# A change to a kernel

A Trainium2 kernel in Tile. Each change is traced through the code before it is run; then its result is given, and at the end why.

## The inputs

From the reference program:

~~~python
D_MODEL = 1024
BATCH = 1
SEQ = 512
DEPTH = 2
DEC_BATCH = 8
DEC_SEQ = 4
PAST_LEN = 4096
PAGE_SIZE = 128
N_BRANCH = 4
MIX_W = D_MODEL // N_BRANCH
POOL_WINDOWS = (2, 4, 8, 16)
POOL_GROUPS = len(POOL_WINDOWS)
POOL_GW = MIX_W // POOL_GROUPS
POOL_PAST = max(POOL_WINDOWS) - 1
RET_HEADS = 4
RET_DK = MIX_W // RET_HEADS
RET_DV = MIX_W // RET_HEADS
RET_CHUNK = 128
ROPE_BASE = 10000.0
SC_WIDTH = 3
RWKV_HEADS = 4
RWKV_HD = MIX_W // RWKV_HEADS
LORA_W = 64
LORA_A = 64
LORA_G = 128
RWKV_COLS = 3 * MIX_W + LORA_W + LORA_A + LORA_G
D_FF = 2816
FFN_WIDTH = 3
NORM_EPS = 1e-6
GN_EPS = 1e-6
RWKV_LN_EPS = 64e-5
L2_EPS = 1e-12
COL_POOL = 0
COL_RET = COL_POOL + MIX_W
COL_SC = COL_RET + 4 * MIX_W
COL_RWKV = COL_SC + 3 * MIX_W
COL_GATE = COL_RWKV + RWKV_COLS
IN_COLS = COL_GATE + N_BRANCH * D_MODEL
kernel_name = 'hybrid_pool_ret_sconv_rwkv7_step'
~~~

The reference program's inputs, by name, type and shape:

~~~text
x_prompt: float32 [1, 512, 1024]
x_sample: float32 [8, 4, 1024]
c_prompt: float32 [1, 1024]
c_sample: float32 [8, 1024]
state_pool: float32 [2, 8, 15, 256]
state_ret: float32 [2, 8, 4, 64, 64]
state_sconv: float32 [2, 8, 2, 256]
state_shift: float32 [2, 8, 1024]
state_wkv: float32 [2, 8, 4, 64, 64]
state_ffn: float32 [2, 8, 2, 5632]
w_ada: float32 [2, 1024, 6144]
b_ada: float32 [2, 6144]
norm1_g: float32 [2, 1024]
norm2_g: float32 [2, 1024]
w_in: float32 [2, 1024, 7168]
pool_w: float32 [2, 4, 64, 64]
pool_scale: float32 [2, 256]
sc_w: float32 [2, 3, 256]
rw_mu: float32 [2, 1024]
rw_w0: float32 [2, 256]
rw_w_lora: float32 [2, 64, 256]
rw_a0: float32 [2, 256]
rw_a_lora: float32 [2, 64, 256]
rw_g_lora: float32 [2, 128, 256]
rw_k_k: float32 [2, 256]
rw_k_a: float32 [2, 256]
rw_r_k: float32 [2, 4, 64]
rw_ln_g: float32 [2, 256]
rw_ln_b: float32 [2, 256]
w_br: float32 [2, 4, 256, 1024]
w_out: float32 [2, 1024, 1024]
w_up: float32 [2, 1024, 5632]
ffn_w: float32 [2, 3, 5632]
w_down: float32 [2, 2816, 1024]
final_g: float32 [1024]
~~~

## The kernel

This version passes the check below. Parts that the changes do not touch are left out, as marked.

~~~python
import math
from contextlib import ExitStack
import numpy as np
import concourse.bass as bass
import concourse.tile as tile
from concourse import mybir
from concourse._compat import with_exitstack
F32 = mybir.dt.float32
F32R = mybir.dt.float32r
AF = mybir.ActivationFunctionType
ALU = mybir.AluOpType
MUL, ADD, SUB, MAX = ALU.mult, ALU.add, ALU.subtract, ALU.max
D = 1024
SEQ = 512
NB = 8
DT = 4
TOK = SEQ + NB * DT
HALF = TOK // 2
PAST_LEN = 4096
D_FF = 2816
NU = 138
KAPPA = -math.exp(-0.5)
RW_UNITS = [22, 23, 18, 19, 16, 17, 20, 21]
SC_UNITS = [10, 14, 12, 11, 15, 13]
PO_UNITS = [0, 1]
RET_UNITS = [2, 4, 6, 8, 3, 5, 7, 9]
FFN_PARTS = [(0, 8), (8, 12), (12, 18), (18, 22)]
C_IDENT, C_ONES, C_BONES, C_TRI, C_TRS, C_MSK, C_MSS, C_RETM, C_RETS, C_MST, C_BM, C_INVC, C_INVW, C_G512, C_G4, C_STK = (
    0, 128, 256, 416, 672, 736, 800, 864, 992, 1024, 1056, 1064, 1094, 1096, 1098, 384)
NCST = 1100
P_G1, P_G2, P_BADA, P_PSC, P_SCW, P_MU, P_A0, P_KK, P_KA, P_RK, P_LNG, P_LNB, P_FFW, P_FG = (
    0, 8, 16, 64, 66, 72, 80, 82, 84, 86, 88, 90, 92, 224)
NPAR = 232
@with_exitstack
def tile_hybrid_step(ctx: ExitStack, tc: tile.TileContext, io: dict):
    nc = tc.nc
    V, S, G, PE = nc.vector, nc.scalar, nc.gpsimd, nc.tensor
    L = io["wst"].shape[0]
    cnt = [0]
    def nm(s):
        cnt[0] += 1
        return f"{s}_{cnt[0]}"
    base = ctx.enter_context(tc.tile_pool(name="base", bufs=1))
    parp = ctx.enter_context(tc.tile_pool(name="parp", bufs=2))
    t4p = ctx.enter_context(tc.tile_pool(name="t4p", bufs=13))
    zrp = ctx.enter_context(tc.tile_pool(name="zrp", bufs=10))
    wp = ctx.enter_context(tc.tile_pool(name="wp", bufs=4))
    drp = ctx.enter_context(tc.tile_pool(name="drp", bufs=2, space=bass.MemoryType.DRAM))
    psd = ctx.enter_context(tc.tile_pool(name="psd", bufs=3, space=bass.MemoryType.PSUM))
    psm = ctx.enter_context(tc.tile_pool(name="psm", bufs=5, space=bass.MemoryType.PSUM))
    def T4(dt=F32, w=(4, TOK)):
        return t4p.tile([128, *w], dt, tag="t4", name=nm("t4"))
    def ZR(n=562, dt=F32):
        return zrp.tile([128, n], dt, tag="zr", name=nm("zr"))
    def PM():
        return psm.tile([128, 512], F32, tag="m", name=nm("pm"))
    def PD():
        return psd.tile([128, 512], F32, tag="d", name=nm("pd"))
    def smp(ap):
        return ap.rearrange("p (b t) -> p b t", t=DT)
    sc = base.tile([128, 8, 32], F32, name="sc")
    S.dma_start(sc, io["ct"])
    cst = base.tile([128, NCST], F32, name="cst")
    S.dma_start(cst[:, 0:C_TRI], io["cst"][:, 0:C_TRI])
    ident = cst[:, C_IDENT:C_IDENT + 128]
    ones = cst[:, C_ONES:C_ONES + 128]
    bones = cst[:, C_BONES:C_BONES + 128]
    eps = base.tile([128, 4], F32, name="eps")
    V.memset(eps[:, 0:1], 1e-6 * 2.0 ** -20)
    V.memset(eps[:, 3:4], 1e-6)
    V.memset(eps[:, 1:2], 64e-5)
    V.memset(eps[:, 2:3], 0.0)
    EPS6, EPSL, ZERO = eps[:, 3:4], eps[:, 1:2], eps[:, 2:3]
    pars = []
    for l in range(L):
        pars.append(parp.tile([128, NPAR], F32, tag="par", name=nm("par")))
    S.dma_start(pars[0], io["par"][0])
    wloaded = {}
    extra_pools = {}
    def load_unit(l, u):
        raw = wp.tile([128, 1024], F32, tag="raw", name=nm("raw"), bufs=3)
        nc.sync.dma_start(raw, io["wst"][l, u])
        dst = extra_pools.get((l, u))
        if dst is None:
            hi = wp.tile([128, 1024], F32R, tag="whi", name=nm("whi"))
            lo = wp.tile([128, 1024], F32R, tag="wlo", name=nm("wlo"))
        else:
            hi, lo = dst()
        S.copy(hi, raw)
        V.tensor_tensor(out=lo, in0=raw, in1=hi, op=SUB)
        wloaded[(l, u)] = (hi, lo)
    order = [(l, u) for l in range(L) for u in range(NU)]
    wpos = [0]
    def prefetch(l, u, ahead):
        while wpos[0] < len(order) and wpos[0] <= l * NU + u + ahead:
            load_unit(*order[wpos[0]])
            wpos[0] += 1
    def getw(l, u, ahead=3):
        prefetch(l, u, ahead)
        return wloaded[(l, u)]
    def mm3(ps, w, s, x, first, last):
        hi, lo = w
        a, b = hi[:, s * 128:(s + 1) * 128], lo[:, s * 128:(s + 1) * 128]
        xh, xl = x
        PE.matmul(ps, lhsT=a, rhs=xh, start=first, stop=False)
        PE.matmul(ps, lhsT=a, rhs=xl, start=False, stop=False)
        PE.matmul(ps, lhsT=b, rhs=xh, start=False, stop=last)
    HS = [(0, HALF), (HALF, TOK)]
    def unit(w, s0, xs, half):
        ps = PD()
        c0, c1 = HS[half]
        n = len(xs)
        for k, (xh, xl) in enumerate(xs):
            mm3(ps[:, :HALF], w, s0 + k, (xh[:, c0:c1], xl[:, c0:c1]), k == 0, k == n - 1)
        return ps
    sgc = ZR(256)
    S.activation(sgc, sc.rearrange("p k j -> p (k j)"), AF.Sigmoid)
    V.tensor_tensor(out=sc.rearrange("p k j -> p (k j)"), in0=sc.rearrange("p k j -> p (k j)"), in1=sgc, op=MUL)
    mods = [parp.tile([128, 48, 9], F32, tag="mod", name=nm("mod")) for _ in range(L)]
    scl = [parp.tile([128, 2, 8, 9], F32, tag="scl", name=nm("scl")) for _ in range(L)]
    def scales(l, secs, ks):
        m = mods[l].rearrange("p (s k) j -> p s k j", k=8)
        for i, (q, pg) in enumerate(((1, P_G1), (4, P_G2))):
            if q in secs:
                V.scalar_tensor_tensor(
                    out=scl[l][:, i, ks, :], in0=m[:, q, ks, :], scalar=1.0,
                    in1=pars[l][:, pg:pg + 8][:, ks].unsqueeze(2).broadcast_to([128, ks.stop - ks.start, 9]), op0=ADD, op1=MUL)
    def ada_first(k):
        ps = PM()
        raw, sb = raws[k], sbs[:, 256 * k:256 * k + 256]
# ... lines 131 to 147 left out
    def ada(l, sec, ns, load):
        W = 256 * ns
# ... lines 150 to 162 left out
        for q in range(2 * ns):
            PE.transpose(pt[:, q * 128:(q + 1) * 128], sb[:, q * 128:(q + 1) * 128], ident)
        V.tensor_tensor(
            out=mods[l][:, 8 * sec:8 * sec + 8 * ns, :].rearrange("p (n q) j -> p n q j", q=2 * ns),
# ... lines 167 to 171 left out
    def ada_load(l, sec, ns):
        def f(k):
            if ns == 1:
                t = wp.tile([128, 1024], F32, tag="raw", name=nm("raw"), bufs=3)
            else:
                t = T4(w=(2176,))[:, 0:2048]
            nc.sync.dma_start(t.rearrange("p (s n) -> p s n", s=ns), io["wada"][l, sec:sec + ns, k].rearrange("s p n -> p s n"))
            return t
        return f
    def ada_all(l, secs, ns):
        for q in secs[::ns]:
            yield from ada(l, q, ns, ada_load(l, q, ns))
    def adv(g, n=1):
        for _ in range(n):
            if next(g, StopIteration) is StopIteration:
                return
    bg, ticks = [], [0]
    def tick():
        ticks[0] += 1
        for every, first, g in bg:
            if ticks[0] >= first and ticks[0] % every == 0:
                adv(g)
    def xk(xt, k):
        return xt[k // 4][:, k % 4, :]
    def sum_sq(acc, x):
        sq = ZR(x.shape[1])
        S.activation(sq, x, AF.Square)
        if acc is None:
            return sq
        V.tensor_tensor(out=acc, in0=acc, in1=sq, op=ADD)
        return acc
    def rstd_of(accs):
# ... lines 204 to 213 left out
        for h in range(len(accs)):
            d = rt if h == 0 else ZR(HALF)
            V.tensor_tensor(out=d[0:n, 0:HALF].rearrange("p (i t) -> p i t", i=4),
                            in0=ident[0:n, 0:n].unsqueeze(1).broadcast_to([n, 4, n]),
                            in1=r[:, 4 * h:4 * h + 4].unsqueeze(2).broadcast_to([n, 4, n]), op=MUL)
            ps = PM()
# ... lines 220 to 222 left out
    def modulate(u, k, half, sA, shA, hh):
        c0, c1 = HS[half]
        npc = HALF if half == 0 else SEQ - HALF
        S.activation(u[:, :npc], u[:, :npc], AF.Identity, bias=shA[:, k, 0:1], scale=sA[:, k, 0:1])
        if half == 1:
            us = smp(u[:, npc:HALF])
            V.tensor_tensor(out=us, in0=us, in1=sA[:, k, 1:9].unsqueeze(2).broadcast_to([128, NB, DT]), op=MUL)
            V.tensor_tensor(out=us, in0=us, in1=shA[:, k, 1:9].unsqueeze(2).broadcast_to([128, NB, DT]), op=ADD)
        split_hilo(u, hh[k // 4][:, k % 4, c0:c1], hh[2 + k // 4][:, k % 4, c0:c1])
    def norm_half(xt, half, acc, sA, shA, hh):
        c0, c1 = HS[half]
        rs = rstd_of([acc])[0]
        yield
        for k in range(8):
            u = ZR(HALF)
            V.tensor_tensor(out=u, in0=xk(xt, k)[:, c0:c1], in1=rs, op=MUL)
            modulate(u, k, half, sA, shA, hh)
            yield
    def norm_final(xt, half, acc):
        c0, c1 = HS[half]
        rs = rstd_of([acc])[0]
        yield
        for k in range(8):
            x = xk(xt, k)[:, c0:c1]
            V.scalar_tensor_tensor(out=x, in0=x, scalar=pars[0][:, P_FG + k:P_FG + k + 1], in1=rs, op0=MUL, op1=MUL)
            nc.sync.dma_start(io["o_y"][:, k, c0:c1], x)
            yield
    def both_halves(run, norm):
        ng = None
        for half in range(2):
            acc = None
            for m in range(8):
                acc = sum_sq(acc, run(m, half))
                if ng:
                    adv(ng, 2 if m else 1)
            if ng:
                adv(ng, 100)
            ng = norm(half, acc)
        return ng
    def new_hh():
        return [T4(F32R) for _ in range(4)]
    def ops_of(hh):
        return [(hh[k // 4][:, k % 4, :], hh[2 + k // 4][:, k % 4, :]) for k in range(8)]
    def residual(xt, m, ps, half, gate):
        c0, c1 = HS[half]
        npc = HALF if half == 0 else SEQ - HALF
        x = xk(xt, m)
        V.scalar_tensor_tensor(out=x[:, c0:c0 + npc], in0=ps[:, :npc], scalar=gate[:, m, 0:1], in1=x[:, c0:c0 + npc],
                               op0=MUL, op1=ADD)
        if half == 1:
            t = ZR(32)
            V.tensor_tensor(out=smp(t), in0=smp(ps[:, npc:HALF]),
                            in1=gate[:, m, 1:9].unsqueeze(2).broadcast_to([128, NB, DT]), op=MUL)
            V.tensor_tensor(out=x[:, SEQ:TOK], in0=x[:, SEQ:TOK], in1=t, op=ADD)
        return x[:, c0:c1]
    def par_rows(par):
        return slice(64 * par, 64 * par + 64)
    def kv_rows(par):
        return slice(64, 128) if par == 0 else slice(0, 64)
    def rsqrt_bones(src_halves, n, scale, bias, out, floor=None):
        for c0, c1 in ((0, HALF), (HALF, TOK)):
            ps = PM()
            PE.matmul(ps[:, :HALF], lhsT=bones, rhs=src_halves[:, c0:c1], start=True, stop=True)
            if floor is not None:
                V.tensor_scalar(out=out[:, c0:c1], in0=ps[:, :HALF], scalar1=floor, scalar2=None, op0=MAX)
                S.activation(out[:, c0:c1], out[:, c0:c1], AF.Ln, bias=ZERO)
            else:
                S.activation(out[:, c0:c1], ps[:, :HALF], AF.Ln, bias=bias, scale=scale)
        S.activation(out[:, 0:TOK], out[:, 0:TOK], AF.Exp, scale=-0.5)
    def split_hilo(src, hi, lo):
        S.copy(hi, src)
        V.tensor_tensor(out=lo, in0=src, in1=hi, op=SUB)
    def rwkv(l, za, zb, M, yD):
        par = pars[l]
        kkb = T4()
        lora = M["lora"]
        sgt = T4(w=(2176,))
        th = sgt[:, 0:TOK]
        sig = sgt[:, 640:640 + 1280].rearrange("p (T c) -> p T c", T=5)
        S.activation(th[0:64, :], za[0:64, 0, :], AF.Tanh)
        G.memset(th[64:65, :], 1.0)
        S.activation(za[:, 1, :], za[:, 1, :], AF.Sigmoid)
        yield
        for T in range(5):
            n = 128 if T < 4 else 32
            psu = PM()
            PE.matmul(psu[0:n, 0:256], lhsT=th[0:65, T * 128:T * 128 + n], rhs=lora[0:65, 0:256], start=True, stop=True)
            S.activation(sig[0:n, T, :], psu[0:n, 0:256], AF.Sigmoid)
        yield
        for p in range(2):
            for c0, c1 in HS:
                ps = PM()
                PE.matmul(ps[:, :HALF], lhsT=lora[64:128, 256 + 128 * p:384 + 128 * p], rhs=za[64:128, 0, c0:c1],
                          start=True, stop=True)
                S.activation(kkb[:, 2 + p, c0:c1], ps[:, :HALF], AF.Sigmoid, bias=par[:, P_A0 + p:P_A0 + p + 1])
        yield
        for p in range(2):
            sq = ZR(TOK)
            S.activation(sq, za[:, 2 + p, :], AF.Square, scale=par[:, P_KK + p:P_KK + p + 1])
            rs = ZR(TOK)
            rsqrt_bones(sq, TOK, None, None, rs, floor=1e-24)
            V.scalar_tensor_tensor(out=kkb[:, p, :], in0=za[:, 2 + p, :], scalar=M["nkk"][:, p:p + 1], in1=rs,
                                   op0=MUL, op1=MUL)
        yield
        for p in range(2):
            tmp = ZR(TOK)
            V.tensor_scalar(out=tmp, in0=kkb[:, 2 + p, :], scalar1=par[:, P_KA + p:P_KA + p + 1],
                            scalar2=M["oma"][:, p:p + 1], op0=MUL, op1=ADD)
            V.scalar_tensor_tensor(out=kkb[:, 2 + p, :], in0=kkb[:, p, :], scalar=-1.0, in1=kkb[:, 2 + p, :], op0=MUL, op1=MUL)
            V.tensor_tensor(out=za[:, 2 + p, :], in0=za[:, 2 + p, :], in1=tmp, op=MUL)
        yield
        LG = [T4(w=(17, 2, 64)) for _ in range(2)]
        BK = T4(w=(17, 2, 64))
        dec = M["dec"]
        bks = None
        for T in range(5):
            n = 128 if T < 4 else 32
            nch = n // 32
            t0 = T * 128
            psc = PM()
            for p in range(2):
                if T < 4:
                    rhs = cst[:, C_TRI:C_TRI + 256]
                else:
                    rhs = cst[0:32, C_TRS:C_TRS + 64]
                PE.matmul(psc[:, 2 * n * p:2 * n * (p + 1)], lhsT=sig[0:n, T, 128 * p:128 * p + 128], rhs=rhs,
                          start=True, stop=True)
            pv = psc[:, 0:4 * n].rearrange("p (q x) -> p q x", q=2)
            e1 = ZR(512)
            E = e1[:, 0:2 * n].rearrange("p (q x) -> p q x", q=2)
            Ei = e1[:, 256:256 + 2 * n].rearrange("p (q x) -> p q x", q=2)
            e2 = ZR(256)
            Ep = e2[:, 0:2 * n].rearrange("p (q x) -> p q x", q=2)
            S.activation(Ep, pv[:, :, n:2 * n], AF.Exp)
            S.activation(E, pv[:, :, 0:n], AF.Exp)
            S.activation(Ei, pv[:, :, 0:n], AF.Exp, scale=-1.0)
            if T < 4:
                G.tensor_copy(dec[:, :, 4 * T:4 * T + 4], E[:, :, 31::32])
            else:
                G.tensor_copy(dec[:, :, 16:24], E[:, :, 3::4])
            for q in range(2):
                r = par_rows(q)
                o = LG[q][r, 4 * T:4 * T + nch, :, :].rearrange("r c p t -> r p c t")
                V.tensor_tensor(
                    out=o[:, :, :, 0:32], in0=kkb[r, 0:2, t0:t0 + n].rearrange("r p (c t) -> r p c t", t=32),
                    in1=Ep[r].rearrange("r p (c t) -> r p c t", t=32), op=MUL)
                V.tensor_tensor(
                    out=o[:, :, :, 32:64], in0=zb[r, 0:2, t0:t0 + n].rearrange("r p (c t) -> r p c t", t=32),
                    in1=E[r].rearrange("r p (c t) -> r p c t", t=32), op=MUL)
            bks = ZR(512)
            bkv = bks[:, 0:4 * n].rearrange("p (w q x) -> p w q x", w=2, q=2)
            V.tensor_tensor(out=bkv[:, 0], in0=kkb[:, 2:4, t0:t0 + n], in1=Ei, op=MUL)
            V.tensor_tensor(out=bkv[:, 1], in0=za[:, 2:4, t0:t0 + n], in1=Ei, op=MUL)
            psA = PM()
            psB = PM()
            for c in range(nch):
                for p in range(2):
                    cc = (c * 2 + p) * 64
                    for w in range(2):
                        for q in range(2):
                            r = par_rows(q)
                            r0 = (64 if q == 0 else 0) + 32 * w
                            PE.matmul(psA[r0:r0 + 32, cc:cc + 64], lhsT=bkv[r, w, p, c * 32:c * 32 + 32],
                                      rhs=LG[q][r, 4 * T + c, p, :], start=True, stop=True)
            for c in range(nch):
                for p in range(2):
                    cc = (c * 2 + p) * 64
                    for w in range(2):
                        for q in range(2):
                            r = par_rows(q)
                            r0 = (64 if q == 0 else 0) + 32 * w
                            PE.matmul(psB[r0:r0 + 32, cc:cc + 64], lhsT=bkv[r, w, p, c * 32:c * 32 + 32],
                                      rhs=ident[r, 64 * q:64 * q + 64], start=True, stop=True)
            mc = C_MSK if T < 4 else C_MSS
            for q in range(2):
                r = kv_rows(q)
                V.tensor_tensor(
                    out=LG[q][r, 4 * T:4 * T + nch, :, :].rearrange("r c p t -> r (c p) t"),
                    in0=psA[r, 0:nch * 128].rearrange("r (x t) -> r x t", t=64),
                    in1=cst[r, mc:mc + 64].unsqueeze(1).broadcast_to([64, 2 * nch, 64]), op=MUL)
            S.copy(BK[:, 4 * T:4 * T + nch, :, :].rearrange("r c p t -> r (c p t)"), psB[:, 0:nch * 128])
            yield
        for p in range(2):
            for c0, c1 in HS:
                ps = PM()
                PE.matmul(ps[:, :HALF], lhsT=lora[:, 512 + 128 * p:640 + 128 * p], rhs=za[:, 1, c0:c1], start=True, stop=True)
                S.copy(kkb[:, p, c0:c1], ps[:, :HALF])
            rk = ZR(TOK)
            V.tensor_tensor(out=rk, in0=zb[:, p, :], in1=za[:, 2 + p, :], op=MUL)
            for c0, c1 in HS:
                ps = PM()
                PE.matmul(ps[:, :HALF], lhsT=M["rkb"][:, p, :], rhs=rk[:, c0:c1], start=True, stop=True)
                V.tensor_tensor(out=kkb[:, 2 + p, c0:c1], in0=ps[:, :HALF], in1=zb[:, 2 + p, c0:c1], op=MUL)
        yield
        scr1 = drp.tile([64, 32, 32], F32, tag="scr1", name=nm("scr1"))
        scr2 = drp.tile([64, 16, 2, 32], F32, tag="scr2", name=nm("scr2"))
        for q in range(2):
            r0 = 64 if q == 0 else 0
            for p in range(2):
                nc.sync.dma_start(scr1[(2 * q + p) * 16:(2 * q + p) * 16 + 16].rearrange("c s t -> s c t"),
                                  LG[q][r0:r0 + 32, 0:16, p, 0:32])
        zaf = za.rearrange("p a b -> p (a b)")
        Nb = zaf[:, 0:1024].rearrange("p (s t) -> p s t", t=32)
        X = zaf[:, 1024:1536].rearrange("p (s t) -> p s t", t=32)
        tm = zaf[:, 1536:2048].rearrange("p (s t) -> p s t", t=32)
        nc.sync.dma_start(Nb[0:64], scr1)
        nc.sync.dma_start(Nb[64:128], scr1)
        nc.sync.dma_start(X, io["xinit"])
        psA2 = PM()
        for p in range(2):
            for q in range(2):
                r = par_rows(q)
                r0 = 64 if q == 0 else 0
                PE.matmul(psA2[r0:r0 + 32, 32 * p:32 * p + 32], lhsT=LG[q][r, 16, p, 0:32], rhs=bkv[r, 0, p, 0:32],
                          start=True, stop=True)
        An = ZR(64)
        IA = ZR(64)
        I2 = ZR(64)
        psN = PM()
        XTs = M["xts"]
        for q in range(2):
            r0 = 64 if q == 0 else 0
            rr = slice(r0, r0 + 32)
            V.tensor_tensor(out=An[rr].rearrange("r (p t) -> r p t", p=2), in0=psA2[rr, 0:64].rearrange("r (p t) -> r p t", p=2),
                            in1=cst[rr, C_MST:C_MST + 32].unsqueeze(1).broadcast_to([32, 2, 32]), op=MUL)
            idb = ident[rr, r0:r0 + 32].unsqueeze(1).broadcast_to([32, 2, 32])
            V.tensor_tensor(out=IA[rr].rearrange("r (p t) -> r p t", p=2), in0=An[rr].rearrange("r (p t) -> r p t", p=2),
                            in1=idb, op=ADD)
            for p in range(2):
                PE.matmul(psN[rr, 32 * p:32 * p + 32], lhsT=An[rr, 32 * p:32 * p + 32], rhs=LG[q][rr, 16, p, 0:32],
                          start=True, stop=True)
            V.tensor_tensor(out=I2[rr].rearrange("r (p t) -> r p t", p=2), in0=psN[rr, 0:64].rearrange("r (p t) -> r p t", p=2),
                            in1=idb, op=ADD)
        psX = PM()
        for p in range(2):
            for q in range(2):
                r0 = 64 if q == 0 else 0
                PE.matmul(psX[32 * q:32 * q + 32, 32 * p:32 * p + 32], lhsT=IA[r0:r0 + 32, 32 * p:32 * p + 32],
                          rhs=I2[r0:r0 + 32, 32 * p:32 * p + 32], start=True, stop=True)
        V.tensor_copy(XTs[0:64].rearrange("r p t -> r (p t)"), psX[0:64, 0:64])
        yield
        for s in range(31):
            nq, m = s // 2 + 1, 31 - s
            V.tensor_tensor(out=tm[:, 0:nq, 0:m], in0=X[:, 0:nq, s:s + 1].broadcast_to([128, nq, m]),
                            in1=Nb[:, s:s + 1, s + 1:32].broadcast_to([128, nq, m]), op=MUL)
            V.tensor_tensor(out=X[:, 0:nq, s + 1:32], in0=X[:, 0:nq, s + 1:32], in1=tm[:, 0:nq, 0:m], op=ADD)
            if s in (10, 20):
                yield
        for h in range(2):
            nc.sync.dma_start(scr2[:, :, h, :], X[64 * h:64 * h + 64])
        XT = M["xt"]
        for q in range(2):
            for p in range(2):
                nc.sync.dma_start(
                    XT[32 * q:32 * q + 32, :, p, :],
                    scr2[(2 * q + p) * 16:(2 * q + p) * 16 + 16].rearrange("c s h t -> (s h) c t"))
        yield
        yield
        def newZ(c0, nch):
            Z = [M["pool"].tile([128, 2, 2, 64], F32, tag=f"z{q}", name=nm("z"), bufs=2) for q in range(2)]
            G.memset(Z[0][64:96], 0.0)
            G.memset(Z[1][0:32], 0.0)
            psV = PM()
            for c in range(nch):
                for p in range(2):
                    cc = (c * 2 + p) * 64
                    for q in range(2):
                        r0 = 96 if q == 0 else 32
                        r = par_rows(q)
                        t0 = 32 * (c0 + c)
                        PE.matmul(psV[r0:r0 + 32, cc:cc + 64], lhsT=zb[r, 2 + p, t0:t0 + 32], rhs=ident[r, 64 * q:64 * q + 64],
                                  start=True, stop=True)
            for q in range(2):
                r0 = 96 if q == 0 else 32
                S.copy(Z[q][r0:r0 + 32, 0:nch].rearrange("r c p i -> r (c p i)"), psV[r0:r0 + 32, 0:nch * 128])
            return Z
        def ginv_sa(psG, xt, Zc):
            gs = M["pool"].tile([64, 2, 64], F32, tag="gs", name=nm("gs"), bufs=2)
            S.copy(gs.rearrange("r p i -> r (p i)"), psG[0:64, 0:128])
            psS = PM()
            for p in range(2):
                for q in range(2):
                    r0 = 64 if q == 0 else 0
                    PE.matmul(psS[r0:r0 + 32, 64 * p:64 * p + 64], lhsT=xt(q, p), rhs=gs[32 * q:32 * q + 32, p, :],
                              start=True, stop=True)
            V.tensor_copy(Zc[0][64:96], psS[64:96, 0:128].rearrange("r (p i) -> r p i", p=2))
            S.copy(Zc[1][0:32], psS[0:32, 0:128].rearrange("r (p i) -> r p i", p=2))
        yv = zb[:, 0:2, :]
        Z = newZ(0, 2)
        for q in range(2):
            G.memset(Z[q][par_rows(q), 0], 0.0)
        Pn = None
        for T in range(4):
            psY = PM()
            pY = psY[:, 0:256].rearrange("p (q x) -> p q x", q=2)
            for c in range(4):
# ... lines 519 to 522 left out
                for p in range(2):
                    for q in range(2):
                        PE.matmul(psG[32 * q:32 * q + 32, 64 * p:64 * p + 64], lhsT=LG[q][:, ch, p, 0:32],
                                  rhs=Z[q][:, c % 2, p, :], start=True, stop=True)
                ginv_sa(psG, lambda q, p: XT[32 * q:32 * q + 32, ch, p, :], [Z[0][:, c % 2], Z[1][:, c % 2]])
                psP = PM()
                for p in range(2):
                    for q in range(2):
                        r = kv_rows(q)
                        PE.matmul(psP[par_rows(q), 64 * p:64 * p + 64], lhsT=BK[r, ch, p, :], rhs=Z[q][r, c % 2, p, :],
                                  start=True, stop=True)
                        PE.matmul(pY[par_rows(q), p, 32 * c:32 * c + 32], lhsT=Z[q][:, c % 2, p, :], rhs=LG[q][:, ch, p, 32:64],
                                  start=True, stop=True)
                pP = psP[:, 0:128].rearrange("r (p i) -> r p i", p=2)
                db = dec[:, :, ch:ch + 1].broadcast_to([128, 2, 64])
                Pt = M["pool"].tile([128, 2, 64], F32, tag="pt", name=nm("pt"), bufs=2)
# ... lines 539 to 542 left out
                Pn = M["pool"].tile([128, 2, 64], F32, tag="pn", name=nm("pn"), bufs=2)
                if ch < 15:
                    Zt, cn = (Z, 1) if c % 2 == 0 else (Zn, 0)
                    for q in range(2):
                        r = par_rows(q)
                        V.tensor_tensor(out=Zt[q][r, cn], in0=Pt[r], in1=db[r], op=MUL)
                G.tensor_tensor(out=Pn, in0=Pt, in1=db, op=MUL)
# ... lines 550 to 552 left out
                if c % 2:
                    Z = Zn
# ... lines 555 to 560 left out
        for q in range(2):
            r = par_rows(q)
            for p in range(2):
                for b in range(NB):
                    PE.matmul(g0v[r, p, :, b, :], lhsT=P0[p][r, 64 * b:64 * b + 64],
                              rhs=LG[q][r, 16, p, :].rearrange("r (w b t) -> r w b t", w=2, t=DT)[:, :, b, :],
                              start=True, stop=True)
        g0 = ZR(128)
        S.copy(g0, psG0[:, 0:128])
        g0s = g0.rearrange("r (p w x) -> r p w x", p=2, w=2)
        for q in range(2):
            G.memset(Z[q][par_rows(q), 0], 0.0)
        psG = PM()
        for p in range(2):
            for q in range(2):
                o = psG[32 * q:32 * q + 32, 64 * p:64 * p + 64]
                PE.matmul(o, lhsT=LG[q][:, 16, p, 0:32], rhs=Z[q][:, 0, p, :], start=True, stop=False)
                PE.matmul(o, lhsT=g0s[:, p, 0, :], rhs=ident[:, 64 * q:64 * q + 64], start=False, stop=True)
        ginv_sa(psG, lambda q, p: XTs[32 * q:32 * q + 32, p, :], [Z[0][:, 0], Z[1][:, 0]])
        yield
        psY = PM()
        pY = psY[:, 0:64].rearrange("p (q x) -> p q x", q=2)
        for p in range(2):
            for q in range(2):
                PE.matmul(pY[par_rows(q), p, :], lhsT=Z[q][:, 0, p, :], rhs=LG[q][:, 16, p, 32:64], start=True, stop=True)
        V.tensor_tensor(out=yv[:, :, SEQ:TOK], in0=pY, in1=g0s[:, :, 1, :], op=ADD)
        for p in range(2):
            Zx = ZR(512)
            psX = PM()
            for q in range(2):
                r = kv_rows(q)
                V.tensor_tensor(out=Zx[r].rearrange("r (b i) -> r b i", b=NB),
                                in0=Z[q][r, 0, p, :].unsqueeze(1).broadcast_to([64, NB, 64]),
                                in1=cst[r, C_BM:C_BM + 8].unsqueeze(2).broadcast_to([64, NB, 64]), op=MUL)
                PE.matmul(psX[par_rows(q), :], lhsT=BK[r, 16, p, :], rhs=Zx[r], start=True, stop=True)
            V.tensor_tensor(out=P0[p], in0=psX, in1=P0[p], op=ADD)
            pb = P0[p].rearrange("r (b i) -> r b i", b=NB)
# ... lines 598 to 600 left out
        for p in range(2):
# ... lines 602 to 611 left out
            S.activation(y, y, AF.Identity, bias=par[:, P_LNB + p:P_LNB + p + 1], scale=par[:, P_LNG + p:P_LNG + p + 1])
            V.tensor_tensor(out=y, in0=y, in1=kkb[:, 2 + p, :], op=ADD)
            V.tensor_tensor(out=y, in0=y, in1=kkb[:, p, :], op=MUL)
            if p == 0:
                yD.append(T4(F32R))
            split_hilo(y, yD[0][:, 2 * p, :], yD[0][:, 2 * p + 1, :])
            yield
    def retention(l, p, rt, M, yB):
# ... lines 620 to 623 left out
        Sb = vk[:, 1600:1920].rearrange("d (T e) -> d T e", T=5)
        for src, dst in ((2, vt), (1, kt)):
            ps = PM()
            for T in range(4):
                PE.transpose(ps[:, 128 * T:128 * T + 128], rt[:, src, 128 * T:128 * T + 128], ident)
            S.copy(dst.rearrange("j T e -> j (T e)"), ps)
        sms = []
        for q in range(2):
            r = par_rows(q)
            ps = PM()
            for T in range(4):
# ... lines 635 to 642 left out
        for T in range(4):
            for q in range(2):
                PE.matmul(pst[par_rows(q), 64 * T:64 * T + 64], lhsT=kt[:, T, par_rows(q)], rhs=vt[:, T, par_rows(q)],
                          start=True, stop=True)
        V.tensor_copy(Sb[:, 1], pst[:, 0:64])
        for T in range(1, 4):
# ... lines 649 to 652 left out
        for T in range(4):
            for q in range(2):
                r = par_rows(q)
                oo = psO[r, 128 * T:128 * T + 128]
                PE.matmul(oo, lhsT=vt[:, T, r], rhs=sms[q][:, 128 * T:128 * T + 128], start=True, stop=(T == 0))
# ... lines 658 to 665 left out
        for q in range(2):
            r = par_rows(q)
            PE.matmul(ps[32 * q:32 * q + 32, 0:32], lhsT=rt[r, 1, SEQ:TOK], rhs=rt[r, 0, SEQ:TOK], start=True, stop=True)
            for i, src in enumerate((2, 1)):
                PE.matmul(pv[32 * q:32 * q + 32, 64 * i:64 * i + 64], lhsT=rt[r, src, SEQ:TOK], rhs=ident[r, 64 * q:64 * q + 64],
                          start=True, stop=True)
        sms_s = ZR(32)
        V.tensor_tensor(out=sms_s[0:64], in0=ps[0:64, 0:32], in1=cst[0:64, C_RETS:C_RETS + 32], op=MUL)
# ... lines 674 to 677 left out
        for q in range(2):
            r = par_rows(q)
            PE.matmul(psO2[r, 0:32], lhsT=vks[32 * q:32 * q + 32, 0:64], rhs=sms_s[32 * q:32 * q + 32, :], start=True, stop=True)
            for b in range(NB):
# ... lines 682 to 684 left out
        V.tensor_tensor(out=o[:, SEQ:TOK], in0=psO2[:, 0:32], in1=o[:, SEQ:TOK], op=ADD)
        Vx = ZR(512)
        V.tensor_tensor(out=Vx[0:64].rearrange("r (b e) -> r b e", b=NB),
                        in0=vks[0:64, 0:64].unsqueeze(1).broadcast_to([64, NB, 64]),
                        in1=cst[0:64, C_BM:C_BM + 8].unsqueeze(2).broadcast_to([64, NB, 64]), op=MUL)
        psX = PM()
        for q in range(2):
            rr = slice(32 * q, 32 * q + 32)
            PE.matmul(psX[par_rows(q), :], lhsT=vks[rr, 64:128], rhs=Vx[rr], start=True, stop=True)
        V.tensor_tensor(out=S0, in0=psX, in1=S0, op=ADD)
        S.activation(S0, S0, AF.Copy, scale=cst[:, C_G4 + p:C_G4 + p + 1])
# ... lines 696 to 701 left out
        V.tensor_tensor(out=o, in0=o, in1=rs, op=MUL)
        V.tensor_tensor(out=o, in0=o, in1=rt[:, 3, :], op=MUL)
# ... lines 704 to 707 left out
    def pad_evac(fn, dst, ps, half, pad):
        if half == 0:
            fn(dst[:, pad:pad + HALF], ps[:, :HALF], slice(0, HALF))
        else:
            n = SEQ - HALF
            fn(dst[:, pad + HALF:pad + SEQ], ps[:, :n], slice(HALF, SEQ))
            d = dst[:, pad + SEQ:pad + SEQ + NB * (pad + DT)].rearrange("p (b t) -> p b t", b=NB)
            fn(d[:, :, pad:pad + DT], smp(ps[:, n:HALF]), None)
    def first_units(k):
        xh, xl = hh[k // 4][:, k % 4, :], hh[2 + k // 4][:, k % 4, :]
        for half in range(2):
            c0, c1 = HS[half]
            for i in range(3):
                mm3(ps0[half][i][:, :HALF], wloaded[(0, i)], k, (xh[:, c0:c1], xl[:, c0:c1]), k == 0, k == 7)
    xs_dram = drp.tile([128, 8, TOK], F32, tag="xs", name="xs")
# ... lines 723 to 726 left out
    def raw_first(k):
        raws.append(T4(w=(2176,)))
        nc.sync.dma_start(raws[k][:, 0:2048], io["wada0"][k])
# ... lines 730 to 759 left out
    for l in range(L):
# ... lines 761 to 763 left out
        mp = mctx.enter_context(tc.tile_pool(name=f"mix{l}", bufs=1, reuse_waits="tile"))
        M = {"pool": mp}
        ld = nc.sync if l == 0 else G
        M["lora"] = mp.tile([128, 768], F32, name=nm("lora"))
        ld.dma_start(M["lora"], io["lora"][l])
        pw = mp.tile([128, 2, 128], F32, name=nm("pw"))
        ld.dma_start(pw, io["poolw"][l])
        M["xt"] = mp.tile([64, 16, 2, 32], F32, name=nm("xt"))
        M["xts"] = mp.tile([64, 2, 32], F32, name=nm("xts"))
        M["dec"] = mp.tile([128, 2, 24], F32, name=nm("dec"))
        M["oma"] = mp.tile([128, 2], F32, name=nm("oma"))
        M["rkb"] = mp.tile([128, 2, 128], F32, name=nm("rkb"))
        M["nkk"] = mp.tile([128, 2], F32, name=nm("nkk"))
        G.tensor_scalar(out=M["nkk"], in0=par[:, P_KK:P_KK + 2], scalar1=-1.0, scalar2=None, op0=MUL)
        omm = mp.tile([128, 8], F32, name=nm("omm"))
        spo = mp.tile([128, 2, NB, 15], F32, name=nm("spo"))
        ld.dma_start(spo, io["s_pool"][l])
        ssc = mp.tile([128, 2, NB, 2], F32, name=nm("ssc"))
        ld.dma_start(ssc, io["s_sc"][l])
        ssh = mp.tile([128, 8, NB], F32, name=nm("ssh"))
        ld.dma_start(ssh, io["s_shift"][l])
        osh = mp.tile([128, 8, 9], F32, name=nm("osh"))
        osc = mp.tile([128, 2, 9, 2], F32, name=nm("osc"))
        opo = mp.tile([128, 2, 9, 15], F32, name=nm("opo"))
# ... lines 788 to 791 left out
        hops = ops_of(hh)
        za, zb = T4(), T4()
        zslot = [(za, 0), (za, 1), (za, 2), (za, 3), (zb, 0), (zb, 1), (zb, 2), (zb, 3)]
        zts = {}
        def evac_rw(i, ps, half):
# ... lines 797 to 804 left out
            if half == 1:
# ... lines 806 to 809 left out
                if i == 7:
                    G.dma_start(io["o_shift"][l], osh)
        ui = 0
        if l == 0:
            prefetch(0, 0, 3)
# ... lines 815 to 826 left out
        for i in range(nfirst, 8):
            w = getw(l, i)
            for half in range(2):
                evac_rw(i, unit(w, 0, hops, half), half)
        ui = 8
        yD, yB = [], []
        rw = rwkv(l, za, zb, M, yD)
        adv(rw, 1)
        bg.append((1, 0, rw))
# ... lines 836 to 839 left out
        def conv3(u, wcol):
            cv = ZR(560)
            S.activation(cv, u[:, 0:560], AF.Copy, scale=wcol(0))
            V.scalar_tensor_tensor(out=cv, in0=u[:, 1:561], scalar=wcol(1), in1=cv, op0=MUL, op1=ADD)
            V.scalar_tensor_tensor(out=cv, in0=u[:, 2:562], scalar=wcol(2), in1=cv, op0=MUL, op1=ADD)
            return cv
        for j, uid in enumerate(SC_UNITS):
            w = getw(l, ui)
            p = uid % 2
            kind = ("C", "B", "h")[(uid - 10) // 2]
            for half in range(2):
# ... lines 851 to 856 left out
                elif kind == "h":
# ... lines 858 to 861 left out
                    C = scs["C"]
                    def fn(o, i, sl):
                        cin = C[:, sl] if sl is not None else smp(C[:, SEQ:TOK])
                        V.tensor_tensor(out=o, in0=i, in1=cin, op=MUL)
# ... lines 866 to 870 left out
                else:
# ... lines 872 to 874 left out
                    if half == 1:
# ... lines 876 to 883 left out
                        if p == 1:
                            G.dma_start(io["o_sc"][l], osc)
            ui += 1
            tick()
        acc = []
        mix = None
        def gates(ys, first, last, hooks=()):
            nonlocal ui, mix
            if last:
                mix = new_hh()
# ... lines 894 to 911 left out
            for m in range(8):
                if m % 4 == 0:
                    wb = getw(l, ui, 2)
                    ui += 1
                w = getw(l, ui, 2)
                ui += 1
                gss = []
                for half in range(2):
# ... lines 920 to 932 left out
        mms = []
        for p, uid in enumerate(PO_UNITS):
            w = getw(l, ui)
            ui += 1
            pu = T4(w=(2176,))
            u, b2, b4 = pu[:, 0:679], pu[:, 680:1359], pu[:, 1360:2039]
# ... lines 939 to 955 left out
            for q in range(2):
                r = par_rows(q)
                f = fin[q]
                fs = f[r, 527:679].rearrange("p (b t) -> p b t", b=NB)[:, :, 15:19]
# ... lines 960 to 968 left out
        def pool_linear(p):
            ya = ZR(TOK)
            for half in range(2):
                c0, c1 = HS[half]
                ps = PM()
                PE.matmul(ps[:, :HALF], lhsT=pw[:, p, :], rhs=mms[p][:, c0:c1], start=True, stop=True)
                S.activation(ya[:, c0:c1], ps[:, :HALF], AF.Copy, scale=par[:, P_PSC + p:P_PSC + p + 1])
            split_hilo(ya, yA[:, 2 * p, :], yA[:, 2 * p + 1, :])
        gates(lambda: yA, False, False, [lambda: pool_linear(0), lambda: pool_linear(1)])
        adv(rw, 2)
        rts = {}
        for j, uid in enumerate(RET_UNITS):
            p, kind = j // 4, j % 4
            w = getw(l, ui)
            ui += 1
            if kind == 0:
                rts[p] = T4()
# ... lines 986 to 1012 left out
        def start_second():
            adv(rg0, 100)
            rg = retention(l, 1, rts[1], M, yB)
            bg.append((1, 0, rg))
            rgs.append(rg)
# ... lines 1018 to 1025 left out
        wop = wctx.enter_context(tc.tile_pool(name=f"wo{l}", bufs=1, reuse_waits="tile"))
        def extra(i):
            def f():
                if i < 2:
                    return (wop.tile([128, 1024], F32R, name=nm("woh")), wop.tile([128, 1024], F32R, name=nm("wol")))
                t = T4(F32R, w=(2176,))
                return t[:, 0:1024], t[:, 1024:2048]
            return f
        for i in range(4):
            extra_pools[(l, ui + 4 + i)] = extra(i)
        xt = [T4(), T4()]
        for i in range(2):
            nc.sync.dma_start(xt[i], xsrc[:, 4 * i:4 * i + 4])
        mops = ops_of(mix)
        hh = new_hh()
        ws = [getw(l, ui + m, 0) for m in range(8)]
        ui += 8
        def run_out(m, half):
            x = residual(xt, m, unit(ws[m], 0, mops, half), half, mod[:, 16:24, :])
            if half == 1:
                prefetch(l, ui + m // 2, -1)
            return x
        ng = both_halves(run_out, lambda half, acc: norm_half(xt, half, acc, scl[l][:, 1], mod[:, 24:32, :], hh))
        wctx.close()
        fctx = ExitStack()
        fp = fctx.enter_context(tc.tile_pool(name=f"ffn{l}", bufs=1, reuse_waits="tile"))
        sff = fp.tile([128, 44, NB, 2], F32, name=nm("sff"))
        G.dma_start(sff, io["s_ffn"][l])
        off = fp.tile([128, 44, 9, 2], F32, name=nm("off"))
# ... lines 1055 to 1059 left out
        def evac_up(j, s, ps, half):
            if half == 0:
                u = ZR(562)
                upads[(j, s)] = u
                G.memset(u[:, 0:2], 0.0)
                G.tensor_copy(u[:, 514:562].rearrange("p (b t) -> p b t", b=NB)[:, :, 0:2], sff[:, 22 * s + j])
            u = upads[(j, s)]
            pad_evac(lambda o, i, sl: S.copy(o, i), u, ps, half, 2)
            if half == 1:
                G.tensor_copy(off[:, 22 * s + j], u[:, 512:562].rearrange("p (x t) -> p x t", t=2)[:, 0:25:3, :])
        def finish_up(j):
            cvs = []
            for s in range(2):
                wc = P_FFW + 3 * (22 * s + j)
                cvs.append(conv3(upads.pop((j, s)), lambda t: par[:, wc + t:wc + t + 1]))
            S.activation(cvs[0], cvs[0], AF.Silu)
            pr = ZR(TOK)
            V.tensor_tensor(out=pr[:, 0:SEQ], in0=cvs[0][:, 0:SEQ], in1=cvs[1][:, 0:SEQ], op=MUL)
            sv = [cv[:, 512:560].rearrange("p (b t) -> p b t", t=6)[:, :, 2:6] for cv in cvs]
            V.tensor_tensor(out=smp(pr[:, SEQ:TOK]), in0=sv[0], in1=sv[1], op=MUL)
            if j % 2 == 0:
                acts[j // 2] = T4(F32R)
            a = acts[j // 2]
            split_hilo(pr, a[:, 2 * (j % 2), :], a[:, 2 * (j % 2) + 1, :])
        def up_pairs(js, first=False):
            nonlocal ui
            if first:
                ws = [getw(l, ui + i, 0) for i in range(2 * len(js))]
                for half in range(2):
                    for i, j in enumerate(js):
                        for s in range(2):
                            evac_up(j, s, unit(ws[2 * i + s], 0, hops, half), half)
                            adv(ng, 2 if i or s else 1)
                    adv(ng, 100)
                for j in js:
                    finish_up(j)
                ui += 2 * len(js)
                return
            for j in js:
                for s in range(2):
                    w = getw(l, ui)
                    ui += 1
                    for half in range(2):
                        evac_up(j, s, unit(w, 0, hops, half), half)
                    tick()
                finish_up(j)
        def down(part):
            nonlocal ui
            k0, k1 = FFN_PARTS[part]
            K = k1 - k0
            aops = [(acts[k // 2][:, 2 * (k % 2), :], acts[k // 2][:, 2 * (k % 2) + 1, :]) for k in range(k0, k1)]
            base_u = ui
            ui += K
            def run(m, half):
                ps = PD()
                c0, c1 = HS[half]
                for k in range(K):
                    ti = m * K + k
                    w = getw(l, base_u + ti // 8, 3)
                    xh, xl = aops[k]
                    mm3(ps[:, :HALF], w, ti % 8, (xh[:, c0:c1], xl[:, c0:c1]), k == 0, k == K - 1)
                return residual(xt, m, ps, half, mod[:, 40:48, :])
            if part == 3:
                return run
            for m in range(8):
                for half in range(2):
                    run(m, half)
                tick()
        up_pairs([0, 1], True)
        up_pairs(range(2, 10))
        down(0)
        up_pairs(range(10, 14))
        down(1)
        up_pairs(range(14, 22))
        G.dma_start(io["o_ffn"][l], off)
        down(2)
        for _, _, g in bg:
            adv(g, 100)
        bg.clear()
        if l + 1 < L:
            nxt = new_hh()
            ng = both_halves(
                down(3), lambda half, acc: norm_half(xt, half, acc, scl[l + 1][:, 0], mods[l + 1][:, 0:8, :], nxt))
            for i in range(2):
                nc.sync.dma_start(xs_dram[:, 4 * i:4 * i + 4], xt[i])
            xsrc = xs_dram
            hh = nxt
        else:
            adv(both_halves(down(3), lambda half, acc: norm_final(xt, half, acc)), 100)
        fctx.close()
def _constants():
    c = np.zeros((128, NCST), np.float32)
    i = np.arange(128)
    r = np.arange(128) % 32
    c[:, C_IDENT:C_IDENT + 128] = np.eye(128)
    c[:, C_ONES:C_ONES + 128] = 1.0 / 1024
    c[:, C_BONES:C_BONES + 128] = (i[:, None] // 64 == i[None, :] // 64)
    same = (i[:, None] // 32 == i[None, :] // 32)
    c[:, C_TRI:C_TRI + 128] = KAPPA * (same & (i[:, None] <= i[None, :]))
    c[:, C_TRI + 128:C_TRI + 256] = KAPPA * (same & (i[:, None] < i[None, :]))
    j = np.arange(32)
    same4 = (j[:, None] // 4 == j[None, :] // 4)
    c[:32, C_TRS:C_TRS + 32] = KAPPA * (same4 & (j[:, None] <= j[None, :]))
    c[:32, C_TRS + 32:C_TRS + 64] = KAPPA * (same4 & (j[:, None] < j[None, :]))
    c[:, C_MSK:C_MSK + 32] = r[:, None] < j[None, :]
    c[:, C_MSK + 32:C_MSK + 64] = r[:, None] <= j[None, :]
    s4 = (r[:, None] // 4 == j[None, :] // 4)
    c[:, C_MSS:C_MSS + 32] = s4 & (r[:, None] < j[None, :])
    c[:, C_MSS + 32:C_MSS + 64] = s4 & (r[:, None] <= j[None, :])
    c[:, C_RETM:C_RETM + 128] = i[:, None] <= i[None, :]
    c[:, C_RETS:C_RETS + 32] = s4 & (r[:, None] <= j[None, :])
    c[:, C_MST:C_MST + 32] = s4 & (r[:, None] > j[None, :])
    c[:, C_BM:C_BM + 8] = (r[:, None] // 4 == np.arange(8)[None, :])
    w = np.array([[2, 8], [4, 16]])[i // 64]
    for p in range(2):
        c[:, C_INVC + 15 * p:C_INVC + 15 * p + 15] = 1.0 / np.minimum(w[:, p:p + 1], np.arange(15)[None, :] + 1)
    c[:, C_INVW:C_INVW + 2] = 1.0 / w
    h = np.arange(4, dtype=np.float64)
    lg = np.log1p(-(2.0 ** (-5.0 - h)))
    for p in range(2):
        hp = 2 * p + i // 64
        c[:, C_G512 + p] = np.exp(lg[hp] * SEQ)
        c[:, C_G4 + p] = np.exp(lg[hp] * DT)
    c[:, C_STK:C_STK + 32] = r[:, None] == np.arange(32)[None, :]
    xinit = np.zeros((128, 16, 32), np.float32)
    for par in range(2):
        for q in range(16):
            xinit[64 * par:64 * par + 64, q, 2 * q + par] = 1.0
    half = 32
    inv = np.float32(10000.0) ** (-np.arange(half, dtype=np.float32) / np.float32(half))
    pos = np.concatenate([np.arange(SEQ), np.tile(PAST_LEN + np.arange(DT), NB)]).astype(np.float32)
    idx = np.concatenate([np.arange(SEQ), np.tile(np.arange(DT), NB)]).astype(np.float64)
    ang = (pos[None, :] * inv.astype(np.float32)[:, None]).astype(np.float32).astype(np.float64)
    cosv, sinv = np.cos(ang), np.sin(ang)
    d = i % 64
    cos = cosv[d % 32]
    sin = np.where(d[:, None] < 32, -1.0, 1.0) * sinv[d % 32]
    rope = np.zeros((4, 128, 2, TOK), np.float32)
    for p in range(2):
        g = lg[2 * p + i // 64][:, None]
        dq = np.exp(g * (idx + 1.0)[None, :])
        dk = np.exp(-g * (idx + 1.0)[None, :]) * 64.0 ** -0.5
        for kind, dd in ((0, dq), (1, dk)):
            rope[2 * kind + p, :, 0] = cos * dd
            rope[2 * kind + p, :, 1] = sin * dd
    return c, xinit, rope
def _tiles(w):
    k, m = w.shape
    return w.reshape(k // 128, 128, m // 128, 128).transpose(2, 0, 1, 3)
def _units(t):
    t = t.reshape(-1, 8, 128, 128)
    return t.transpose(0, 2, 1, 3).reshape(-1, 128, 1024)
def _stream(w_in, w_br, w_out, w_up, w_down):
    ti = _tiles(w_in)
    tb = [_tiles(w_br[n]) for n in range(4)]
    out = [_units(ti[RW_UNITS + SC_UNITS])]
    def branch(n):
        for h in range(0, 8, 4):
            out.append(_units(np.ascontiguousarray(tb[n][h:h + 4])))
            out.append(_units(ti[24 + 8 * n + h:28 + 8 * n + h]))
# ... lines 1220 to 1228 left out
    def up(a, b):
        out.append(_units(tu[[x for j in range(a, b) for x in (j, 22 + j)]]))
    def down(part):
        a, b = FFN_PARTS[part]
        out.append(_units(np.ascontiguousarray(td[:, a:b])))
    up(0, 10)
# ... lines 1235 to 1241 left out
def _cols(v, n):
    return v.reshape(n, 128).T
def _pack(a):
    L = a["w_in"].shape[0]
# ... lines 1246 to 1292 left out
def _outs(L):
    return {"o_y": (128, 8, TOK), "o_pool": (L, 128, 2, 9, 15), "o_ret_p": (L, 128, 2, 64), "o_ret_s": (L, 128, 2, 512),
            "o_sc": (L, 128, 2, 9, 2), "o_shift": (L, 128, 8, 9), "o_wkv_p": (L, 128, 2, 64), "o_wkv_s": (L, 128, 2, 512),
            "o_ffn": (L, 128, 44, 9, 2)}
# ... lines 1297 to 1311 left out
def kernel(**inputs):
# ... lines 1313 to 1315 left out
    L = a["w_in"].shape[0]
# ... lines 1317 to 1319 left out
    for name, v in arrays.items():
        feed[f"in_{name}"] = np.ascontiguousarray(v)
        io[name] = nc.dram_tensor(f"in_{name}", v.shape, mybir.dt.from_np(v.dtype), kind="ExternalInput").ap()
    outs = _outs(L)
    for name, shape in outs.items():
        io[name] = nc.dram_tensor(name, shape, F32, kind="ExternalOutput").ap()
# ... lines 1326 to 1330 left out
~~~

## The check

Each version is built for the chip and then run in the instruction-level simulator with its race detector on. The run must end, and the outputs must be finite and agree with the reference within bounds. A version can fail by a data race, a semaphore race, a deadlock, NaN or inf, wrong values, a read of memory that it has not written, or a refusal by the build. The simulator fills memory that was never written with NaN and refuses most reads of bytes that still belong to an earlier tile. Tile gives a tile its slot at its first write; tiles of one tag take their slots in the order in which the code first writes them, while other ready work may be reordered; a deadlock over slots is found when the kernel is built.

## Change 1, to the kernel above

~~~diff
--- before.py
+++ after.py
@@ -24,7 +24,7 @@
 SC_UNITS = [10, 14, 12, 11, 15, 13]
 PO_UNITS = [0, 1]
 RET_UNITS = [2, 4, 6, 8, 3, 5, 7, 9]
-FFN_PARTS = [(0, 8), (8, 12), (12, 18), (18, 22)]
+FFN_PARTS = [(0, 8), (8, 12), (12, 16), (16, 22)]
 C_IDENT, C_ONES, C_BONES, C_TRI, C_TRS, C_MSK, C_MSS, C_RETM, C_RETS, C_MST, C_BM, C_INVC, C_INVW, C_G512, C_G4, C_STK = (
     0, 128, 256, 416, 672, 736, 800, 864, 992, 1024, 1056, 1064, 1094, 1096, 1098, 384)
 NCST = 1100
~~~

### Trace

1. One hunk, one line: `FFN_PARTS` changes its last two ranges, (12, 18), (18, 22) to (12, 16), (16, 22). Touched: `K` in `down(2)` (6 to 4) and `down(3)` (4 to 6), the `acts` each reads, `base_u`, the weight units in tags `whi`/`wlo` (4 slots) and `raw` (3), PSUM tag `d` (3), tag `t4` (13), and the host slicing `td[:, a:b]`.

2. Does the unit stream still match? A part has 8 output tiles times K tiles, 8 per unit, so K units. Before, parts took 8 + 4 + 6 + 4 = 22; now 8 + 4 + 4 + 6 = 22, so `NU = 138` is kept. The printed host `down(part)` reads the same constant as the device, and `ti = m * K + k` walks the m-major order of `td[:, a:b]`. The calls after `up(0, 10)` are left out in `_stream`; its `down` calls index parts through the same table. No shift shows.

3. Are the activations written before use? `down(2)` reads k 12..15, that is `acts[6]` and `acts[7]`; `down(3)` reads k 16..21, `acts[8]` to `acts[10]`. `up_pairs(range(10, 14))` writes j 12 and 13, and `up_pairs(range(14, 22))` the rest, both before `down(2)`. Closed.

4. Is there room in tag `t4`? During `down(3)`: `xt` 2, `acts` 3, `nxt` 4, a total of 9 of 13, with the old `hh` dead after the last up unit. Before it was 8. Nothing is squeezed there.

5. `down(2)` with K = 4: the loop is `for m in range(8): for half in range(2): run(m, half)`. Both halves of one m come together, so m = 0 and m = 1 use unit 0, m = 2 and 3 unit 1, m = 7 unit 3. A unit is finished before the stream moves far on; four slots are enough.

6. `down(3)` is different: `return run` hands it to `both_halves`, whose outer loop is `for half in range(2)` and inner loop `for m in range(8)`. Every unit is thus read in half 0 and again in half 1. `getw` returns the stored `wloaded[(l, u)]`; nothing is reloaded. If the part ends the stream, its units are 132..137, named a..f here.

7. Old shape, K = 4: four units in four slots, all kept until half 1. The prefetch with ahead 3 also emits the next layer's units during half 0, but half 1's first matmuls need only units already loaded, so those loads can wait without holding anything up. It closes with `bufs=4`.

8. New shape, half 0 by hand: m = 0 reads ti 0..5 (a); m = 1 ti 6..11 (a, b); m = 2 ti 12..17 (b, c); m = 3 ti 18..23 (c); m = 4 ti 24..29 (d); m = 5 ti 30..35 (d for 30, 31, then e); m = 6 ti 36..41 (e, f); m = 7 ti 42..47 (f). Six units must be present in four slots. Do any use extra space? The printed `extra_pools` entries cover `(l, ui + 4 + i)` for the output projection only, before `ui += 8`; `load_unit` otherwise takes `wp.tile(..., tag="whi")`.

9. Unit e's first write, `S.copy(hi, raw)`, is the fifth in the tag for this part. It needs a slot among a, b, c, d. Each of these has accessors in half 1: a at m = 0 and 1, b at m = 1 and 2, c at m = 2 and 3, d at m = 4 and 5. None is released until half 1 has run at least m = 0 and m = 1.

10. Could half 1 run early, as other ready work? Its m = 0 matmul needs only a, `acts` and a `PD()` tile. Tag `d` tiles are first written in code order. Half 0's m = 5 tile starts on d, but stops at ti 32 for e. The m = 6 tile has its first write at ti 36, on e. Half 1's m = 0 tile comes after the m = 6 and m = 7 tiles in that tag, so it cannot be first written before e exists.

11. The cycle: e waits for the release of a; a waits for half 1, m = 0 and 1; those wait for the first write of half 0's m = 6 PSUM tile; that waits for e. No reload, extra slot or reorder of the printed code breaks it. It is not an early overwrite, since a tile's release depends on all of its accessors.

12. Weighing: the stream, activations and `t4` space hold. The four-slot weight tags cannot keep six units across two half passes, and the cycle is certain on every schedule, in layer 0 already. The forecast is a slot deadlock found when the kernel is built, before any value is computed.

Verdict before the run: it deadlocks (chance of passing: 4 in 100).

### Result

The version deadlocked.

~~~text
DeadlockException: Deadlock detected!
Tile z_1853_14447 (needed by I-14449, InstMemset from kernel.py::483) is waiting for a slot of tag 'z0' of pool 'mix1' (bufs=2); all of that tag's slots are held by z_1812_14199, z_1816_14217.
Tile z_1854_14448 (needed by I-14450, InstMemset from kernel.py::484) is waiting for a slot of tag 'z1' of pool 'mix1' (bufs=2); all of that tag's slots are held by z_1813_14200, z_1817_14218.
Tile whi_1468_11407 (needed by I-11409, InstTensorCopy from kernel.py::89) is waiting for a slot of tag 'whi' of pool 'wp' (bufs=4); all of that tag's slots are held by whi_1430_11156, whi_1441_11233, whi_1450_11301, whi_1463_11373.
Tile raw_1484_11515 (needed by I-11516, InstDMACopy from kernel.py::82) is waiting for a slot of tag 'raw' of pool 'wp' (bufs=3); all of that tag's slots are held by raw_1467_11405, raw_1472_11440, raw_1479_11480.
If the tiles on a line above must be live at the same time, raise bufs= for their tag or give some of them another tag.
  line 1326, in kernel: with tile.TileContext(nc) as tc:
~~~

## Trying a fix

Steps 8, 9 and 11 hold: whi_1468 is unit e, and whi_1430, whi_1441, whi_1450, whi_1463 are a to d. The raw_1484 and mix1 z0/z1 waits likely follow. Two units need space outside the four-slot tags; step 4 shows t4 has it.

~~~diff
--- before.py
+++ after.py
@@ -1111,4 +1111,7 @@
             base_u = ui
             ui += K
+            if part == 3:
+                for i in range(4, K):
+                    extra_pools[(l, base_u + i)] = extra(i)
             def run(m, half):
                 ps = PD()
~~~

Units e and f each place hi and lo in one t4 tile, so a to d fill the four whi/wlo slots and half 0 can end. Registration comes early enough: the last prefetch of down(2) reaches only c. The t4 count becomes xt 2, acts 3, extras 2, nxt 4: 11 of 13, with the extras first written before nxt. The tile width already occurs in this tag. Left-out t4 users and the left-out host stream calls remain the risk. Chance of passing: 88 in 100.

The patched version passed the check.

The run confirms that the build now ends and the values agree in the simulator; the patched version was not run on a chip. The patch cures the fault for the check and keeps all of change 1. It gives up two `t4` slots while `down(3)` uses them, which later tiles of that tag may have to wait for. Raising `bufs` of `whi` and `wlo` to six is another place, if the memory, not counted here, allows. The run does not show how full `t4` got; 11 is a count of printed lines.

## Why change 1 failed

The deciding rule is Tile's, as the check states it: tiles of one tag are first written in code order, and a slot is given at that first write. A slot also stays held until the last use of its tile. Here the `PD()` tiles of half 1 come after those of half 0's m = 6 and m = 7 in tag `d`, and both of these first need e or f, so half 1 cannot start and release a weight slot. This part must therefore find places for all its units in the first sweep. The original `(18, 22)` was protected because its four units exactly filled the four slots.

On a chip. The build stops while the instructions are being ordered, so no program exists and nothing reaches a chip.

The trace in hindsight. The forecast was right, by the real cause. Steps 8 to 11 decided it, and they hold. Counting again, with units a to f starting at ti 0, 8, 16, 24, 32 and 40, agrees. Step 2 rested on left-out lines of `_stream`; the patched version keeps the new `FFN_PARTS` and its values pass, which settles that doubt for the simulator. Step 4's room in `t4` is also borne out: the patched version takes two more tiles there, 11 of 13 by the printed lines, and passes.

To carry over. When a change regroups work over a weight pool, check for each loop that sweeps its units more than once, without reloading, that the units of one sweep do not exceed the places they can take, or that the later sweep can release a slot before the first one needs it. Here a total kept at 22 hid a part grown from four units to six.
